# Delta-rule phase: decay-mask arithmetic moved from the Pool engine to the Vector engine, and a shorter lag between the scan and the substitution

A Trainium2 kernel in raw Bass, reviewed for correctness before it was run.

## The reference

~~~python
import math
import jax, jax.numpy as jnp
from jax import lax
import numpy as np
D_MODEL = 1024
BATCH = 1
SEQ = 1024
DEPTH = 2
CTX_LEN = 256
GRID_W = 64
N_MIXERS = 2
EPS = 1e-6
FN_EXPAND = 2
FN_WIDTH = FN_EXPAND * D_MODEL
FN_GROUPS = 8
FN_GROUP_DIM = FN_WIDTH // FN_GROUPS
DN_HEADS = 8
DN_DK = 128
DN_DV = 256
DN_QK_WIDTH = DN_HEADS * DN_DK
DN_V_WIDTH = DN_HEADS * DN_DV
DN_QKV_WIDTH = 2 * DN_QK_WIDTH + DN_V_WIDTH
DN_PROJ_WIDTH = DN_QKV_WIDTH + DN_V_WIDTH + 4 * DN_HEADS
DN_CONV = 3
DN_CHUNK = 64
N_FOURIER_LAYERS = (DEPTH + 1) // 2
N_DELTA_LAYERS = DEPTH // 2
kernel_name = "hybrid_fourier_gdn_prefix_backbone"
def rmsnorm(x, g):
    xf = x.astype(jnp.float32)
    y = xf * lax.rsqrt(jnp.mean(xf * xf, axis=-1, keepdims=True) + EPS)
    return (y * g.astype(jnp.float32)).astype(x.dtype)
def l2norm(x):
    return x * lax.rsqrt(jnp.sum(x * x, axis=-1, keepdims=True) + EPS)
def adaln(cond, w, b):
    m = jax.nn.silu(cond) @ w + b
    return jnp.split(m, 3, axis=-1)
def fourier_mix(h, w_in, w_grp, w_out):
    u, z = jnp.split(h @ w_in, 2, axis=-1)
    b_, l_ = u.shape[:2]
    u = u.reshape(b_, l_, FN_GROUPS, FN_GROUP_DIM).astype(jnp.float32)
    f = jnp.real(jnp.fft.fft2(u, axes=(1, 3), norm="ortho")).astype(h.dtype)
    f = jnp.einsum("blgc,gcd->blgd", f, w_grp).reshape(b_, l_, FN_WIDTH)
    return (f * jax.nn.silu(z)) @ w_out
def short_conv_silu(u, w, rows, cols):
    b_, l_, ch = u.shape
    y = lax.conv_general_dilated(
        u.reshape(b_, rows, cols, ch), w[:, :, None, :].astype(u.dtype),
        window_strides=(1, 1), padding="SAME",
        dimension_numbers=("NHWC", "HWIO", "NHWC"), feature_group_count=ch)
    return jax.nn.silu(y.reshape(b_, l_, ch))
def gated_delta_chunked(q, k, v, g, beta, s0, with_output):
    b_, h_, l_, dk = q.shape
    dv = v.shape[-1]
    c_ = DN_CHUNK
    n_ = l_ // c_
    q = q.reshape(b_, h_, n_, c_, dk)
    k = k.reshape(b_, h_, n_, c_, dk)
    v = v.reshape(b_, h_, n_, c_, dv)
    g = jnp.cumsum(g.reshape(b_, h_, n_, c_), axis=-1)
    beta = beta.reshape(b_, h_, n_, c_)
    lower = jnp.tril(jnp.ones((c_, c_), dtype=bool))
    strict = jnp.tril(jnp.ones((c_, c_), dtype=bool), -1)
    diff = g[..., :, None] - g[..., None, :]
    decay = jnp.where(lower, jnp.exp(jnp.where(lower, diff, 0.0)), 0.0)
    kb = k * beta[..., None]
    kk = jnp.einsum("bhnid,bhnjd->bhnij", kb, k)
    a_mat = jnp.eye(c_, dtype=q.dtype) + jnp.where(strict, kk * decay, 0.0)
    rhs = jnp.concatenate([v * beta[..., None], kb * jnp.exp(g)[..., None]], axis=-1)
    sol = lax.linalg.triangular_solve(a_mat, rhs, left_side=True, lower=True, unit_diagonal=True)
    u, w = sol[..., :dv], sol[..., dv:]
    g_last = g[..., -1]
    k_tail = k * jnp.exp(g_last[..., None] - g)[..., None]
    to_scan = lambda t: jnp.moveaxis(t, 2, 0)
    if with_output:
        qk = jnp.einsum("bhnid,bhnjd->bhnij", q, k) * decay
        q_head = q * jnp.exp(g)[..., None]
        xs = tuple(map(to_scan, (u, w, k_tail, g_last, q_head, qk)))
    else:
        xs = tuple(map(to_scan, (u, w, k_tail, g_last)))
    def step(state, xs_c):
        u_c, w_c, kt_c, gl_c = xs_c[:4]
        v_new = u_c - jnp.einsum("bhcd,bhde->bhce", w_c, state)
        s_next = state * jnp.exp(gl_c)[..., None, None] + jnp.einsum("bhcd,bhce->bhde", kt_c, v_new)
        if with_output:
            qh_c, qk_c = xs_c[4:]
            o = jnp.einsum("bhcd,bhde->bhce", qh_c, state) + jnp.einsum("bhij,bhje->bhie", qk_c, v_new)
            return s_next, o
        return s_next, None
    s_final, o = lax.scan(step, s0, xs)
    if with_output:
        o = jnp.moveaxis(o, 0, 2).reshape(b_, h_, l_, dv)
    return o, s_final
def delta_project(h, w_in, conv_w, a_log, dt_bias, rows, cols):
    b_, l_, _ = h.shape
    p = h @ w_in
    qkv, z, a, bb = jnp.split(p, [DN_QKV_WIDTH, DN_QKV_WIDTH + DN_V_WIDTH,
                                  DN_QKV_WIDTH + DN_V_WIDTH + 2 * DN_HEADS], axis=-1)
    qkv = short_conv_silu(qkv, conv_w, rows, cols).astype(jnp.float32)
    q, k, v = jnp.split(qkv, [DN_QK_WIDTH, 2 * DN_QK_WIDTH], axis=-1)
    q = l2norm(q.reshape(b_, l_, DN_HEADS, DN_DK)).transpose(0, 2, 1, 3) * (DN_DK ** -0.5)
    k = l2norm(k.reshape(b_, l_, DN_HEADS, DN_DK)).transpose(0, 2, 1, 3)
    v = v.reshape(b_, l_, DN_HEADS, DN_DV).transpose(0, 2, 1, 3)
    a = a.astype(jnp.float32).reshape(b_, l_, 2, DN_HEADS)
    bb = bb.astype(jnp.float32).reshape(b_, l_, 2, DN_HEADS)
    g = -jnp.exp(a_log.astype(jnp.float32)) * jax.nn.softplus(a + dt_bias.astype(jnp.float32))
    beta = jax.nn.sigmoid(bb)
    g = jnp.transpose(g, (2, 0, 3, 1))
    beta = jnp.transpose(beta, (2, 0, 3, 1))
    return q, k, v, z, g, beta
def delta_output(o, z, norm_g, w_out):
    b_, h_, l_, dv = o.shape
    o = o * lax.rsqrt(jnp.mean(o * o, axis=-1, keepdims=True) + EPS) * norm_g.astype(jnp.float32)
    o = o.transpose(0, 2, 1, 3).reshape(b_, l_, h_ * dv).astype(z.dtype)
    return (o * jax.nn.silu(z)) @ w_out
def delta_mix(h_lat, h_ctx, w_in, conv_w, a_log, dt_bias, norm_g, w_out, rows, ctx_output):
    b_ = h_lat.shape[0]
    ql, kl, vl, zl, gl, bl = delta_project(h_lat, w_in, conv_w, a_log, dt_bias, rows, GRID_W)
    qc, kc, vc, zc, gc, bc = delta_project(h_ctx, w_in, conv_w, a_log, dt_bias, 1, h_ctx.shape[1])
    s0 = jnp.zeros((b_, DN_HEADS, DN_DK, DN_DV), jnp.float32)
    o_lat = 0.0
    o_ctx = 0.0
    for d in range(2):
        f = (lambda t: jnp.flip(t, axis=2)) if d == 1 else (lambda t: t)
        oc, s_ctx = gated_delta_chunked(f(qc), f(kc), f(vc), f(gc[d]), f(bc[d]), s0, ctx_output)
        ol, _ = gated_delta_chunked(f(ql), f(kl), f(vl), f(gl[d]), f(bl[d]), s_ctx, True)
        o_lat = o_lat + f(ol)
        if ctx_output:
            o_ctx = o_ctx + f(oc)
    out_lat = delta_output(o_lat, zl, norm_g, w_out)
    out_ctx = delta_output(o_ctx, zc, norm_g, w_out) if ctx_output else None
    return out_lat, out_ctx
def setup_inputs(seed: int = 0) -> dict:
    key = jax.random.key(seed)
    ks = jax.random.split(key, 20)
    f32 = jnp.float32
    D = D_MODEL
    nrm = lambda k, shape, s: jax.random.normal(k, shape, f32) * s
    log_dt = jax.random.uniform(ks[15], (N_DELTA_LAYERS, 2, DN_HEADS), f32,
                                math.log(1e-3), math.log(1e-1))
    dt = jnp.exp(log_dt)
    return {
        "x": nrm(ks[0], (BATCH, SEQ, D), 1.0),
        "c": nrm(ks[1], (BATCH, D), 1.0),
        "ctx": nrm(ks[2], (BATCH, CTX_LEN, D), 1.0),
        "c_ctx": nrm(ks[3], (D,), 1.0),
        "mod_w": nrm(ks[4], (DEPTH, D, 3 * D), 0.5 * D ** -0.5),
        "mod_b": nrm(ks[5], (DEPTH, 3 * D), 0.01),
        "norm_g": 1.0 + nrm(ks[6], (DEPTH, D), 0.01),
        "final_g": 1.0 + nrm(ks[7], (D,), 0.01),
        "fn_w_in": nrm(ks[8], (N_FOURIER_LAYERS, D, 2 * FN_WIDTH), D ** -0.5),
        "fn_w_grp": nrm(ks[9], (N_FOURIER_LAYERS, FN_GROUPS, FN_GROUP_DIM, FN_GROUP_DIM), FN_GROUP_DIM ** -0.5),
        "fn_w_out": nrm(ks[10], (N_FOURIER_LAYERS, FN_WIDTH, D), FN_WIDTH ** -0.5),
        "dn_w_in": nrm(ks[11], (N_DELTA_LAYERS, D, DN_PROJ_WIDTH), D ** -0.5),
        "dn_conv": nrm(ks[12], (N_DELTA_LAYERS, DN_CONV, DN_CONV, DN_QKV_WIDTH), 1.0 / DN_CONV),
        "dn_a_log": jnp.log(jax.random.uniform(ks[13], (N_DELTA_LAYERS, 2, DN_HEADS), f32, 1.0, 16.0)),
        "dn_dt_bias": dt + jnp.log(-jnp.expm1(-dt)),
        "dn_norm_g": 1.0 + nrm(ks[14], (N_DELTA_LAYERS, DN_DV), 0.01),
        "dn_w_out": nrm(ks[16], (N_DELTA_LAYERS, DN_V_WIDTH, D), DN_V_WIDTH ** -0.5),
    }
def reference(x, c, ctx, c_ctx, mod_w, mod_b, norm_g, final_g, fn_w_in, fn_w_grp, fn_w_out,
              dn_w_in, dn_conv, dn_a_log, dn_dt_bias, dn_norm_g, dn_w_out):
    rows = x.shape[1] // GRID_W
    h_lat, h_ctx = x, ctx
    cond_lat = c[:, None, :]
    cond_ctx = c_ctx[None, None, :]
    for i in range(DEPTH):
        last = i == DEPTH - 1
        mixer = i % N_MIXERS
        j = i // N_MIXERS
        sh_l, sc_l, gt_l = adaln(cond_lat, mod_w[i], mod_b[i])
        n_lat = rmsnorm(h_lat, norm_g[i]) * (1.0 + sc_l) + sh_l
        need_ctx = (not last) or mixer == 1
        if need_ctx:
            sh_c, sc_c, gt_c = adaln(cond_ctx, mod_w[i], mod_b[i])
            n_ctx = rmsnorm(h_ctx, norm_g[i]) * (1.0 + sc_c) + sh_c
        if mixer == 0:
            out_lat = fourier_mix(n_lat, fn_w_in[j], fn_w_grp[j], fn_w_out[j])
            out_ctx = fourier_mix(n_ctx, fn_w_in[j], fn_w_grp[j], fn_w_out[j]) if not last else None
        else:
            out_lat, out_ctx = delta_mix(n_lat, n_ctx, dn_w_in[j], dn_conv[j], dn_a_log[j],
                                         dn_dt_bias[j], dn_norm_g[j], dn_w_out[j], rows,
                                         not last)
        h_lat = h_lat + gt_l * out_lat
        if not last:
            h_ctx = h_ctx + gt_c * out_ctx
    return rmsnorm(h_lat, final_g)
_drawn_inputs = setup_inputs
def setup_inputs(seed=0):
    import zlib
    import numpy as np
    out = dict(_drawn_inputs(seed))
    spreads = {}
    factors = {'ctx': 29.168,
     'c_ctx': 29.956,
     'mod_b': 5.865,
     'norm_g': 8.0,
     'final_g': 34.193,
     'dn_norm_g': 59.831}
    for name, (base, spread) in spreads.items():
        noise = np.random.default_rng([zlib.crc32(name.encode()), seed]).standard_normal(out[name].shape)
        drawn = base * np.exp(spread * noise) if base else spread * noise
        out[name] = __import__('jax').numpy.asarray(drawn.astype(out[name].dtype))
    for name, factor in factors.items():
        out[name] = (out[name] * factor).astype(out[name].dtype)
    return out
~~~

## The kernel before

This version passed the check below.

Parts that the change does not touch are left out, as marked.

~~~python
from contextlib import ExitStack
import numpy as np
import concourse.bass as bass
from concourse import mybir
F32 = mybir.dt.float32
I32 = mybir.dt.int32
F32R = mybir.dt.float32r
ACT = mybir.ActivationFunctionType
ALU = mybir.AluOpType
AXX = mybir.AxisListType.X
P = 128
D = 1024
KT = D // P
LAT, CTX = 1024, 256
TOK = LAT + CTX
NL, NC_ = LAT // P, CTX // P
NT = NL + NC_
HL, HC = LAT // 2, CTX // 2
GW = 64
GR = LAT // GW
EPS = 1e-6
FG, FD = 8, 256
FW = FG * FD
H, DK, DV = 8, 128, 256
BIG = -1.0e30
KB = 1024
def bcast(ap, shape):
    return ap.broadcast_to(shape)
class Core:
    def __init__(self, nc):
# ... lines 31 to 43 left out
        self.psum = nc.alloc_psum_tensor("psum", [P, 8 * 512], F32)
        dr = lambda n, s: nc.dram_tensor(n, s, F32, kind="Internal").ap()
# ... lines 46 to 52 left out
        self.v_d = dr("v_scr", (TOK, FW))
    def at(self, name, shape, kb, dt=F32):
        if name not in self.placed:
            self.placed[name] = self.nc.alloc_sbuf_tensor_at(name, shape, dt, offset=self.base + int(kb * KB))
        return self.placed[name]
def split_parts(eng, hi, lo, x, signal, value):
    eng.tensor_copy(hi, x).then_inc(signal, 1)
    eng.wait_ge(signal, value)
    return eng.tensor_tensor(lo, x, hi.bitcast(F32), ALU.subtract)
def product3(pe, out, w, x, start, stop):
    pe.matmul(out, w[0], x[0], start=start, stop=False)
    pe.matmul(out, w[0], x[1], start=False, stop=False)
    return pe.matmul(out, w[1], x[0], start=False, stop=stop)
def sems(nc, stack, kept=None):
    def sem(name):
        handle = stack.enter_context(nc.semaphore(name))
# ... lines 69 to 72 left out
COL_MODB, COL_G, COL_C, COL_CC, COL_DN = 0, 48, 64, 72, 80
# ... lines 74 to 79 left out
def input_phase(core, io):
# ... lines 81 to 103 left out
    NCH = 12
    with ExitStack() as st:
# ... lines 106 to 119 left out
        def _(sp):
            sp.dma_start(core.ident[:], io["ident"]).then_inc(id_in, 16)
            r = lambda a: a.rearrange("(n p) -> n p", p=P)
            for lo, src in ((COL_MODB, io["mod_b"].rearrange("l (n p) -> (l n) p", p=P)),
                            (COL_G, io["norm_g"].rearrange("l (n p) -> (l n) p", p=P)),
                            (COL_C, io["c"].rearrange("l (n p) -> (l n) p", p=P)),
                            (COL_CC, r(io["c_ctx"])),
                            (COL_DN, io["dn_norm_g"].rearrange("l (n p) -> (l n) p", p=P))):
                sp.dma_start(rows[lo:lo + src.shape[0], :], src).then_inc(rows_in, 16)
            xv = io["x"][0].rearrange("(n p) d -> p n d", p=P)
            sp.dma_start(xn[:, 0:4, :], xv[:, 0:4, :]).then_inc(x_in[0], 16)
# ... lines 131 to 178 left out
        def _(dve):
# ... lines 180 to 227 left out
            for k in range(KT):
                dve.wait_ge(nT_hi, k + 1)
                dve.tensor_tensor(nTl[:, k, :], nT[:, k, :], nTh[:, k, :].bitcast(F32), ALU.subtract)
            mod_chunks(8, 4)
        @block.gpsimd
        def _(pool):
            pool.wait_ge(fold_rdy, 1)
            pool.tensor_tensor(xm[:, 0:4, :], xn[:, 0:4, :], xm[:, 0:4, :], ALU.subtract).then_inc(odd_rdy, 1)
            pool.tensor_tensor(xm[:, 4, :], xn[:, 8, :], xm[:, 4, :], ALU.subtract).then_inc(odd_rdy, 1)
        @block.tensor
        def _(pe):
# ... lines 239 to 293 left out
def z_phase(core, io):
# ... lines 295 to 306 left out
    TILES = FW // P
    SET = [0, 1536]
    with ExitStack() as st:
# ... lines 310 to 335 left out
        def _(pe):
            with pe.Fori(0, TILES // 2) as i:
                for s in range(2):
                    pe.wait_ge(w_rdy, i * 2 + (s + 1))
                    pe.wait_ge(zs_rdy, i * 2 + (s + 1))
                    for lo, c in ((0, 512), (512, 512), (1024, 256)):
                        for k in range(KT):
                            last = product3(pe, psum[:, SET[s] + lo:SET[s] + lo + c], [q[:, k, :] for q in w[s]],
                                            [q[:, k, lo:lo + c] for q in n], k == 0, k == KT - 1)
                    last.then_inc(z_mm, 1)
                    pe.wait_ge(mz_in[s], i * 16 + 16)
# ... lines 347 to 369 left out
        def _(dve):
            dve.sem_inc(mz_rdy, 2)
            for k in range(KT):
                dve.tensor_copy(pqTh[:, k, :], pqT[:, k, :]).then_inc(pq_hi, 1)
                dve.wait_ge(pq_hi, k + 1)
                dve.tensor_tensor(pqTl[:, k, :], pqT[:, k, :], pqTh[:, k, :].bitcast(F32), ALU.subtract)
            with dve.Fori(0, TILES // 2) as i:
                for s in range(2):
# ... lines 378 to 387 left out
def fourier_phase(core, io):
# ... lines 389 to 404 left out
    PQ, EO, CW = 0, 1536, 3072
    LC = 1024 + 2 * HC
    with ExitStack() as st:
# ... lines 408 to 460 left out
        def _(pe):
# ... lines 462 to 471 left out
            def p_q(g, m):
                pe.wait_ge(w_rdy, g * 2 + (m + 1))
                pe.wait_ge(pq_rdy, g * 2 + (m + 1))
                for lo, n in ((0, 512), (512, 512), (1024, 256)):
                    for k in range(KT):
                        last = product3(pe, psum[:, PQ + lo:PQ + lo + n], [q[:, k, :] for q in w[m]],
                                        [q[:, k, lo:lo + n] for q in pqT], k == 0, k == KT - 1)
                last.then_inc(pq_mm, 1)
            def e_o(g, s, m):
# ... lines 481 to 483 left out
                pe.wait_ge(f_rdy, g * 2 + (m + 1))
                for t, off, lo, n in ((0, 0, 0, HL), (1, 512, HL, HL), (0, 1024, LAT, HC), (1, 1024 + HC, LAT + HC, HC),
                                      (0, LC, HL, 2), (0, LC + 2, LAT + HC, 2)):
                    for k in range(2):
                        last = product3(pe, psum[:, EO + off:EO + off + n], [q[:, t, k, m * P:(m + 1) * P] for q in csw[s]],
                                        [q[:, k, lo:lo + n] for q in pq[s]], k == 0, k == 1)
                last.then_inc(eo_mm, 1)
            def body(g, s, gi):
# ... lines 492 to 523 left out
        def _(dve):
            dve.sem_inc(f_rdy, 1)
            dve.sem_inc(y_rdy, 2)
            def low_part(x, parts):
                return dve.tensor_tensor(parts[1], x, parts[0].bitcast(F32), ALU.subtract)
            def out(g, m):
                dve.wait_ge(es_rdy, g * 2 + (m + 1))
                for o, lo, L in ((512, 0, LAT), (1024 + HC, HL, CTX)):
                    t0, h = (0 if L == LAT else LAT), L // 2
                    for op, dst in ((ALU.subtract, f[:, m, t0 + 1:t0 + h]), (ALU.add, f[:, m, t0 + L - 1:t0 + h:-1])):
                        last = dve.tensor_tensor(dst, es[:, m, lo + 1:lo + h], psum[:, EO + o + 1:EO + o + h], op)
                last.then_inc(f_rdy, 1)
                dve.wait_ge(f_rdy, g * 2 + (m + 2))
# ... lines 537 to 559 left out
def output_phase(core, io, layer):
# ... lines 561 to 585 left out
    with ExitStack() as st:
# ... lines 587 to 723 left out
        def _(pool):
            def body(n, s, i, c):
                pool.wait_ge(t_free, n + 3)
                pool.sem_inc(core.carried, 1)
                hi, lo = (q[:, :, bass.ts(n, P)] for q in n1)
                pool.tensor_copy(hi, nf[s][:]).then_inc(hi_rdy, 1)
                pool.wait_ge(hi_rdy, n + 1)
                pool.tensor_tensor(lo, nf[s][:], hi.bitcast(F32), ALU.subtract).then_inc(n1_rdy, 1)
            if not last_layer:
                pool.sem_inc(n1_rdy, 2)
                tiles_loop(pool, body)
def project_phase(core, io):
# ... lines 736 to 739 left out
    PADR, PADC = GR + 2, GW + 2
    NPAD = PADR * PADC + CTX + 2
# ... lines 742 to 761 left out
    QO, KO, VO, ZO, AO = 0, D, 2 * D, 2 * D + FW, 2 * D + 2 * FW
# ... lines 763 to 765 left out
    SET = [0, 1536]
    FULL, LATO = ((0, 512), (512, 512), (1024, 256)), ((0, 512), (512, 512))
    with ExitStack() as st:
# ... lines 769 to 785 left out
        T = {"q": 0, "k": 2, "qT": 5, "v0": 7, "kT": 10, "v1": 13}
        NB = 16
# ... lines 788 to 835 left out
        def _(pe):
            pe.wait_ge(misc_in, 64)
            pe.wait_ge(wab_hi, 2)
            for lo, n in FULL:
                for k in range(KT):
                    last = product3(pe, psum[0:32, lo:lo + n], [q[:, k, :] for q in wabs], [q[:, k, lo:lo + n] for q in n1],
                                    k == 0, k == KT - 1)
            last.then_inc(abT_mm, 1)
# ... lines 844 to 852 left out
            with pe.Fori(0, H) as hh:
                def product(j, groups):
                    pe.wait_ge(w_rdy, hh * 6 + (j + 1))
                    pe.wait_ge(evac, hh * 6 + (j + 1))
                    for lo, n in groups:
                        for k in range(KT):
                            last = product3(pe, psum[:, SET[j % 2] + lo:SET[j % 2] + lo + n],
                                            [q[:, k, :] for q in w[j % 2]], [q[:, k, lo:lo + n] for q in n1],
                                            k == 0, k == KT - 1)
                    last.then_inc(mm, 1)
# ... lines 863 to 893 left out
        def _(act):
# ... lines 895 to 906 left out
            with act.Fori(0, H) as hh:
# ... lines 908 to 930 left out
                act.wait_ge(taps_used, hh + 1)
                for j, lo in ((0, hh), (1, hh + 8), (2, hh * 2 + 16), (3, hh * 2 + 17)):
                    last = act.activation(cwh[:, j, :], cw[:, bass.ds(lo, 1), :].rearrange("p a n -> p (a n)"), ACT.Copy)
                last.then_inc(taps, 1)
                cm = lambda t: t[:].rearrange("p (t c) -> p t c", c=P)
# ... lines 936 to 976 left out
        def _(dve):
# ... lines 978 to 984 left out
            ga = psum[:, 0:320].rearrange("p (n c) -> p n c", c=32)
            dt = ab[:, 0, :].unsqueeze(1).broadcast_to([P, NT, 16])
            n = [0]
            def link(ins):
# ... lines 989 to 991 left out
            link(dve.tensor_copy(gw[3][:], ga[:, :, 16:32]))
            link(dve.tensor_tensor(gw[0][:], ga[:, :, 0:16], dt, ALU.add))
            link(dve.tensor_scalar(gw[1][:], gw[0][:], -1.0, None, ALU.mult))
            link(dve.tensor_tensor(gw[1][:], gw[1][:], gw[0][:], ALU.max))
# ... lines 996 to 1009 left out
            with dve.Fori(0, H) as hh:
                NV = 8 + 3 * 10
# ... lines 1012 to 1030 left out
                        if j and t in (4, 5):
                            last = dve.scalar_tensor_tensor(ac, c[:, t - 3:t - 3 + CTX], tap(t), ac, ALU.mult, ALU.add)
                            chain(last)
                    return last
                def norm(j, x, tiles, scale):
                    nb = (tiles + 3) // 4
                    dve.wait_ge(sq_rdy, hh * 5 + (2 if j == 0 else 5))
                    dve.reduce_sum(ssq[:, j, 2, 0:tiles], sq[:, 0:tiles, :], AXX).then_inc(red, 1)
                    dve.wait_ge(red, hh * 4 + (2 * j + 1))
                    dve.tensor_scalar(ssq[:, j, 0, 0:tiles], ssq[:, j, 2, 0:tiles], EPS, 1.0 / scale ** 2, ALU.add, ALU.mult).then_inc(var, 1)
                    dve.wait_ge(std, hh * 2 + (j + 1))
                    dve.reciprocal(ssq[:, j, 2, 0:tiles], ssq[:, j, 1, 0:tiles]).then_inc(red, 1)
                    dve.wait_ge(red, hh * 4 + (2 * j + 2))
                    dve.wait_ge(tfree, hh * NB + (2 + T["qk"[j]] + nb))
                    dve.tensor_tensor(x[:], x[:], ssq[:, j, 2, 0:tiles].unsqueeze(2).broadcast_to([P, tiles, P]),
                                      ALU.mult).then_inc(nrm, 1)
                dve.wait_ge(taps, hh + 1)
                convolve(0).then_inc(conv, 1)
                convolve(1).then_inc(conv, 1)
                norm(0, qt, NL, DK ** -0.5)
                convolve(2).then_inc(conv, 1)
                norm(1, kt, NT, 1.0)
                convolve(3).then_inc(conv, 1)
                dve.wait_ge(conv, hh * 4 + 4)
                dve.sem_inc(taps_used, 1)
                assert at[0] == NV
class Steps:
    def __init__(self, names):
        self.names = names.split()
        self.n = len(self.names)
    def done(self, step, name):
        return step * self.n + (self.names.index(name) + 1)
NB = 32
TOP = (5, 6)
SUBST = " ".join(f"m{k} a{k}" for k in range(NB - 1))
PE_EV = Steps("gb gp kk0 kk1 kk2 kk3 " + " ".join(f"rp{r}" for r in range(NB // 2)) + " x5 d5 t5 x6 t6 "
              + " ".join(f"{w}{p}" for w in ("ks", "vn", "o", "su") for p in range(4)))
ACT_EV = Steps("eg el tl dt hi tt x5 x6 vn0 vn1 vn2 vn3")
DVE_EV = Steps("gps td gm na0 na1 na2 na3 pt lo " + SUBST + " tr tu5 tt5 tt6 "
               + " ".join(f"{w}{p}" for w in ("r", "oa", "su") for p in range(4)))
POOL_EV = Steps("gc gms db bc z qg kg kta")
def delta_phase(core, io):
    nc, psum, ident = core.nc, core.psum, core.ident
    o = core.at("o", [P, NL, FW], 0)
    per = lambda n, shape, kb, dt=F32: [core.at(f"{n}_{d}", shape, 64 + 60 * d + kb, dt) for d in range(2)]
    S = per("S", [P, H, DV], 0)
    kq = per("kq", [P, H, 2, P], 8)
    kk = per("kk", [P, H, P], 16)
    v = per("v", [P, H, DV], 20)
    T = per("T", [P, H, P], 28)
    TT = per("TT", [P, H, P], 32)
    X = per("X", [P, H, P], 36)
    nA = per("nA", [P, H, P], 40)
    DT = per("DT", [P, H, P], 44)
    EG = per("EG", [P, H, P], 48)
    QG = per("QG", [P, H, P], 52)
    R = per("R", [P, H, NB], 56)
    tmp = per("tmp", [P, H, NB], 57)
    ahi = per("ahi", [P, H, NB], 58, F32R)
    alo = per("alo", [P, H, NB], 59, F32R)
    U = core.at("U", [P, 2, P], 184)
    NM = core.at("NM", [P, 2, P], 185)
    lm = core.at("lm", [P, 2, 2, 64], 186, I32)
    sel = core.at("sel", [P, NB, P], 187, F32R)
    selst = core.at("selst", [P, NB, P], 0)
    eye = core.at("eye", [P, NB], 203)
    small = lambda n, k: [core.at(f"{n}_{d}", [P, H], 203.125 + (2 * k + d) / 32) for d in range(2)]
    gc, bc, nb, gps, td, tl, el = (small(n, k) for k, n in enumerate(("gc", "bc", "nb", "gps", "td", "tl", "el")))
    kT_v = core.kT_d.rearrange("h p (n t) -> n p h t", t=P)
    qT_v = core.qT_d.rearrange("h p (n t) -> n p h t", t=P)
    k_v = core.k_d.rearrange("(n p) (h c) -> n p h c", p=P, h=H)
    v_v = core.v_d.rearrange("(n p) (h c) -> n p h c", p=P, h=H)
    LAST = (P - 1, 0)
    b3 = lambda a: a[:].unsqueeze(2).broadcast_to([P, H, P])
    quad = [slice(NB * q, NB * (q + 1)) for q in range(4)]
    def half(t, l, which):
# ... lines 1107 to 1112 left out
    with ExitStack() as st:
# ... lines 1114 to 1116 left out
        pe_done = [sem("pe_fwd"), sem("pe_bwd")]
        act_done = [sem("act_fwd"), sem("act_bwd")]
        dve_done = [sem("dve_fwd"), sem("dve_bwd")]
        pool_done = [sem("pool_fwd"), sem("pool_bwd")]
        block = st.enter_context(nc.Block())
        def bank(d, b):
# ... lines 1123 to 1154 left out
        def _(sp):
# ... lines 1156 to 1159 left out
            def load_kq(a):
                if not a.first:
                    sp.wait_ge(pe_done[a.d], PE_EV.done(a.step - 1, "kk3"))
                    sp.wait_ge(pool_done[a.d], POOL_EV.done(a.step - 1, "kg"))
                sp.dma_start(kq[a.d][:, :, 0, :], kT_v[a.chunk]).then_inc(kT_in[a.d], 16)
                if a.lat:
# ... lines 1166 to 1180 left out
        def _(pe):
            def decays(a):
                d = a.d
                pe.wait_ge(pool_done[d], POOL_EV.done(a.step, "gc"))
                if not a.first:
                    pe.wait_ge(dve_done[d], DVE_EV.done(a.step - 1, "su3"))
                for h in range(H):
                    last = pe.matmul(bank(d, h // 4)[:, (h % 4) * P:(h % 4 + 1) * P],
                                     gc[d][:, h:h + 1].broadcast_to([P, P]), U[:, d, :], start=True, stop=True)
                last.then_inc(pe_done[d], 1)
                pe.matmul(bank(d, 2)[:, 0:H], U[:, d, :], gc[d][:], start=True, stop=True).then_inc(pe_done[d], 1)
            def products(a):
                d = a.d
                pe.wait_ge(kT_in[d], a.step * 16 + 16)
                if a.lat:
                    pe.wait_ge(qT_in[d], a.step * 16 - 16)
                pe.wait_ge(act_done[d], ACT_EV.done(a.step, "el"))
                for p in range(4):
                    for h in (2 * p, 2 * p + 1):
# ... lines 1200 to 1205 left out
                    last.then_inc(pe_done[d], 1)
            def replicate(a, r):
                d = a.d
                if r == 0:
                    pe.wait_ge(dve_done[d], DVE_EV.done(a.step, "lo"))
                if r >= 4:
                    pe.wait_ge(dve_done[d], DVE_EV.done(a.step, f"a{2 * (r - 4) + 1}"))
                for k in (2 * r, 2 * r + 1):
                    if k == NB - 1:
# ... lines 1215 to 1220 left out
            def double(a, l):
                d, xc = a.d, a.d
                if l == 5:
                    pe.wait_ge(dve_done[d], DVE_EV.done(a.step, "tr"))
                    pe.wait_ge(act_done[d], ACT_EV.done(a.step, "tt"))
                else:
                    pe.wait_ge(dve_done[d], DVE_EV.done(a.step, "tt5"))
                for h in range(H):
                    last = pe.matmul(packed(bank(d, 0), l)[:, h], nA[d][:, h, :], half(T[d], l, xc)[:, h], start=True, stop=True)
                last.then_inc(pe_done[d], 1)
                pe.wait_ge(act_done[d], ACT_EV.done(a.step, f"x{l}"))
                if l == 5:
                    for h in range(H):
# ... lines 1234 to 1238 left out
            def scan(a, n):
# ... lines 1240 to 1242 left out
                if n < 4:
                    if n == 0:
                        pe.wait_ge(pool_done[d], POOL_EV.done(a.step, "kg"))
                        pe.wait_ge(dve_done[d], DVE_EV.done(a.step, "tt6"))
                        if a.first:
                            pe.wait_ge(init_rdy, 1)
                    for h in heads:
                        last = pe.matmul(out(h), EG[d][:, h, :], S[d][:, h, :], start=True, stop=True)
                elif n < 8:
                    pe.wait_ge(dve_done[d], DVE_EV.done(a.step, f"r{p}"))
                    for h in heads:
                        last = pe.matmul(out(h), TT[d][:, h, :], v[d][:, h, :], start=True, stop=True)
                elif n < 12:
                    if not a.lat:
                        if p == 3:
                            pe.wait_ge(pe_done[d], PE_EV.done(a.step, "vn3"))
                            pe.sem_inc(pe_done[d], 4)
                        return
                    pe.wait_ge(pool_done[d], POOL_EV.done(a.step, "qg"))
                    pe.wait_ge(act_done[d], ACT_EV.done(a.step, f"vn{p}"))
                    for h in heads:
                        pe.matmul(out(h), QG[d][:, h, :], S[d][:, h, :], start=True, stop=False)
                        last = pe.matmul(out(h), DT[d][:, h, :], v[d][:, h, :], start=False, stop=True)
                else:
                    pe.wait_ge(pool_done[d], POOL_EV.done(a.step, "kta"))
                    if a.lat:
                        pe.wait_ge(dve_done[d], DVE_EV.done(a.step, f"oa{p}"))
                    else:
                        pe.wait_ge(act_done[d], ACT_EV.done(a.step, f"vn{p}"))
                    for h in heads:
                        last = pe.matmul(out(h), kk[d][:, h, :], v[d][:, h, :], start=True, stop=True)
                last.then_inc(pe_done[d], 1)
            def start(a):
                pe.wait_ge(tab_in, 64)
                pe.wait_ge(sel_rdy, 1)
                decays(a)
                products(a)
            def half_step(a, other, nxt):
                for t in range(20):
                    if t < 16 and other is not None:
                        scan(other, t)
                    if t >= 4:
                        replicate(a, t - 4)
                if nxt is not None:
                    decays(nxt)
                double(a, 5)
                if nxt is not None:
                    products(nxt)
                double(a, 6)
            def end(a):
                for t in range(16):
                    scan(a, t)
            all_halves(pe, half_step, start, end)
        @block.scalar
        def _(act):
            def decays(a):
                d = a.d
                gb = psum[:, 2048 * d:2048 * d + 1024].rearrange("p (h c) -> p h c", h=H)
                act.wait_ge(dve_done[d], DVE_EV.done(a.step, "gm"))
                act.activation(EG[d][:], gb, ACT.Exp).then_inc(act_done[d], 1)
                act.activation(el[d][:].unsqueeze(2), gb[:, :, LAST[d]:LAST[d] + 1], ACT.Exp).then_inc(act_done[d], 1)
                act.activation(tl[d][:], td[d][:], ACT.Exp).then_inc(act_done[d], 1)
                act.wait_ge(pool_done[d], POOL_EV.done(a.step, "gms"))
                act.activation(DT[d][:], nA[d][:], ACT.Exp).then_inc(act_done[d], 1)
            def high_parts(a):
                d = a.d
                act.wait_ge(dve_done[d], DVE_EV.done(a.step, "na3"))
                for q in quad:
                    last = act.activation(ahi[d][q], nA[d][q, :, q], ACT.Copy)
                last.then_inc(act_done[d], 1)
            def to_TT(a):
                d = a.d
                act.wait_ge(dve_done[d], DVE_EV.done(a.step, f"a{NB - 2}"))
                act.wait_ge(pool_done[d], POOL_EV.done(a.step, "z"))
                for q in quad:
                    last = act.activation(TT[d][q, :, q], R[d][q], ACT.Copy)
                last.then_inc(act_done[d], 1)
            def x_out(a, l):
                d = a.d
                act.wait_ge(pe_done[d], PE_EV.done(a.step, f"x{l}"))
                act.activation(half(X[d], l, d), packed(bank(d, 0), l), ACT.Copy).then_inc(act_done[d], 1)
            def v_new(a, p):
                d = a.d
                act.wait_ge(pe_done[d], PE_EV.done(a.step, f"vn{p}"))
                for h in (2 * p, 2 * p + 1):
                    last = act.activation(v[d][:, h, :], head2(d, p)[:, h % 2, :], ACT.Copy, scale=bc[d][:, h:h + 1])
                last.then_inc(act_done[d], 1)
            def half_step(a, other, nxt):
                high_parts(a)
                if other is not None:
                    for p in range(4):
                        v_new(other, p)
                to_TT(a)
                if nxt is not None:
                    decays(nxt)
                x_out(a, 5)
                x_out(a, 6)
            def end(a):
                for p in range(4):
                    v_new(a, p)
            act.wait_ge(tab_in, 64)
            act.activation(sel[:], selst[:], ACT.Copy).then_inc(sel_rdy, 1)
            act.wait_ge(init_rdy, 1)
            all_halves(act, half_step, decays, end)
        @block.vector
        def _(dve):
            for d in (0, 1):
                dve.memset(X[d][:], 0.0)
                dve.memset(S[d][:], 0.0)
            dve.wait_ge(sel_rdy, 1)
            dve.memset(o[:], 0.0).then_inc(init_rdy, 1)
            dve.wait_ge(init_rdy, 1)
            dve.wait_ge(nm_rdy, 1)
            def decays(a):
                d, sig = a.d, dve_done[a.d]
                gb = psum[:, 2048 * d:2048 * d + 1024].rearrange("p (h c) -> p h c", h=H)
                dve.wait_ge(pe_done[d], PE_EV.done(a.step, "gp"))
                dve.tensor_copy(gps[d][:], bank(d, 2)[:, 0:H]).then_inc(sig, 1)
                dve.wait_ge(sig, DVE_EV.done(a.step, "gps"))
                dve.tensor_tensor(td[d][:], gb[:, :, LAST[d]], gps[d][:], ALU.subtract).then_inc(sig, 1)
                dve.tensor_tensor(nA[d][:], gb, NM[:, d, :].unsqueeze(1).broadcast_to([P, H, P]), ALU.add).then_inc(sig, 1)
            def products(a):
                d, sig = a.d, dve_done[a.d]
                dve.wait_ge(pool_done[d], POOL_EV.done(a.step, "db"))
                for p in range(4):
                    dve.wait_ge(pe_done[d], PE_EV.done(a.step, f"kk{p}"))
                    hs = slice(2 * p, 2 * p + 2)
                    dve.tensor_tensor(nA[d][:, hs, :], head2(d, p)[:, :, 0:P], nA[d][:, hs, :], ALU.mult).then_inc(sig, 1)
                    if a.lat:
                        last = dve.tensor_tensor(DT[d][:, hs, :], head2(d, p)[:, :, P:2 * P], DT[d][:, hs, :], ALU.mult)
                if a.lat:
                    last.then_inc(sig, 1)
                else:
                    dve.wait_ge(sig, DVE_EV.done(a.step, "na3"))
                    dve.sem_inc(sig, 1)
            def low_parts(a):
                d = a.d
                dve.wait_ge(act_done[d], ACT_EV.done(a.step, "hi"))
                for q in quad:
                    last = dve.tensor_tensor(alo[d][q], nA[d][q, :, q], ahi[d][q].bitcast(F32), ALU.subtract)
                last.then_inc(dve_done[d], 1)
            def substitute(a, r):
                d, sig = a.d, dve_done[a.d]
                dve.wait_ge(pe_done[d], PE_EV.done(a.step, f"rp{r}"))
                for k in (2 * r, 2 * r + 1):
                    if k == NB - 1:
                        continue
                    if k:
                        dve.wait_ge(sig, DVE_EV.done(a.step, f"a{k - 1}"))
                    else:
                        dve.wait_ge(pool_done[d], POOL_EV.done(a.step, "z"))
                    j = k if d == 0 else NB - 1 - k
                    i = slice(j + 1, NB) if d == 0 else slice(0, j)
                    n = NB - 1 - k
                    row = head2(d, r % 4)[:, k % 2, :].rearrange("p (h i) -> p h i", h=H)[:, :, i]
                    dve.tensor_tensor(tmp[d][:, :, 0:n], row, R[d][:, :, j:j + 1].broadcast_to([P, H, n]), ALU.mult).then_inc(sig, 1)
                    dve.wait_ge(sig, DVE_EV.done(a.step, f"m{k}"))
                    dve.tensor_tensor(R[d][:, :, i], R[d][:, :, i], tmp[d][:, :, 0:n], ALU.add).then_inc(sig, 1)
            def to_T(a):
                d, sig = a.d, dve_done[a.d]
                dve.wait_ge(sig, DVE_EV.done(a.step, f"a{NB - 2}"))
                for q in quad:
                    last = dve.transpose(T[d][q, :, q], R[d][q])
                last.then_inc(sig, 1)
            def merge(a, l):
                d, sig = a.d, dve_done[a.d]
                xc, tc = d, 1 - d
                if l == 5:
                    dve.wait_ge(pe_done[d], PE_EV.done(a.step, "d5"))
                    dve.sem_inc(core.carried, 1)
                    dve.copy_predicated(half(T[d], l, xc), mask(l, 1 - d), packed(bank(d, 1), l)).then_inc(sig, 1)
                dve.wait_ge(pe_done[d], PE_EV.done(a.step, f"t{l}"))
                dve.sem_inc(core.carried, 1)
                dve.copy_predicated(half(TT[d], l, tc), mask(l, d), packed(bank(d, 2), l)).then_inc(sig, 1)
            def scan(a, n):
                d, p, sig = a.d, n % 4, dve_done[a.d]
                hs = slice(2 * p, 2 * p + 2)
                if n < 4:
                    if n == 0:
                        dve.wait_ge(v_in[d], a.step * 16 + 16)
                    dve.wait_ge(pe_done[d], PE_EV.done(a.step, f"ks{p}"))
                    dve.tensor_tensor(v[d][:, hs, :], v[d][:, hs, :], head2(d, p), ALU.subtract).then_inc(sig, 1)
                elif 8 <= n < 12:
                    if a.lat:
                        dve.wait_ge(pe_done[d], PE_EV.done(a.step, f"o{p}"))
                        oc = o[:, bass.ds(a.chunk, 1), 512 * p:512 * p + 512].rearrange("p a c -> p (a c)")
                        dve.tensor_tensor(oc, oc, bank(d, p), ALU.add).then_inc(sig, 1)
                    elif p == 3:
                        dve.wait_ge(sig, DVE_EV.done(a.step, "r3"))
                        dve.sem_inc(sig, 4)
                elif n >= 12:
                    dve.wait_ge(pe_done[d], PE_EV.done(a.step, f"su{p}"))
                    if n == 12:
                        dve.wait_ge(act_done[d], ACT_EV.done(a.step, "el"))
                    for h in (2 * p, 2 * p + 1):
                        last = dve.scalar_tensor_tensor(S[d][:, h, :], S[d][:, h, :], el[d][:, h:h + 1],
                                                        head2(d, p)[:, h % 2, :], ALU.mult, ALU.add)
                    last.then_inc(sig, 1)
            def start(a):
                decays(a)
                products(a)
            def half_step(a, other, nxt):
                for t in range(20):
                    if t < 16 and other is not None:
                        scan(other, t)
                    if t == 3:
                        low_parts(a)
                    if t >= 4:
                        substitute(a, t - 4)
                to_T(a)
                if nxt is not None:
                    decays(nxt)
                merge(a, 5)
                if nxt is not None:
                    products(nxt)
                merge(a, 6)
            def end(a):
                for t in range(16):
                    scan(a, t)
            all_halves(dve, half_step, start, end)
        @block.gpsimd
        def _(pool):
            pool.wait_ge(tab_in, 64)
            pool.tensor_scalar(NM[:], U[:], -1.0, -BIG, ALU.add, ALU.mult).then_inc(nm_rdy, 1)
            def chunk_cols(a, dst, src):
                return pool.tensor_copy(dst[a.d][:], src[:, bass.ds(a.chunk, 1), 8 * a.d:8 * a.d + 8].rearrange("p a h -> p (a h)"))
            def decays(a):
                d, sig = a.d, pool_done[a.d]
                if not a.first:
                    pool.wait_ge(pe_done[d], PE_EV.done(a.step - 1, "gp"))
                chunk_cols(a, gc, core.gtok)
                chunk_cols(a, nb, core.nbeta).then_inc(sig, 1)
                pool.wait_ge(dve_done[d], DVE_EV.done(a.step, "gm"))
                pool.tensor_tensor(nA[d][:], nA[d][:], b3(gps[d]), ALU.subtract).then_inc(sig, 1)
                pool.wait_ge(act_done[d], ACT_EV.done(a.step, "dt"))
                pool.tensor_tensor(nA[d][:], DT[d][:], b3(nb[d]), ALU.mult).then_inc(sig, 1)
            def half_step(a, other, nxt):
                d, sig = a.d, pool_done[a.d]
                if not a.first:
                    pool.wait_ge(pe_done[d], PE_EV.done(a.step - 1, "su3"))
                chunk_cols(a, bc, core.beta).then_inc(sig, 1)
                pool.memset(T[d][:], 0.0)
                pool.memset(TT[d][:], 0.0)
                pool.tensor_copy(R[d][:], eye[:].unsqueeze(1).broadcast_to([P, H, NB])).then_inc(sig, 1)
                pool.wait_ge(kT_in[d], a.step * 16 + 16)
                if a.lat:
                    pool.wait_ge(qT_in[d], a.step * 16 - 16)
                    pool.tensor_tensor(QG[d][:], kq[d][:, :, 1, :], EG[d][:], ALU.mult).then_inc(sig, 1)
                    pool.wait_ge(sig, POOL_EV.done(a.step, "qg"))
                else:
                    pool.wait_ge(sig, POOL_EV.done(a.step, "z"))
                    pool.sem_inc(sig, 1)
                pool.tensor_tensor(EG[d][:], kq[d][:, :, 0, :], EG[d][:], ALU.mult).then_inc(sig, 1)
                pool.wait_ge(k_in[d], a.step * 16 + 16)
                pool.tensor_tensor(kk[d][:], kk[d][:], b3(tl[d]), ALU.mult).then_inc(sig, 1)
                if nxt is not None:
                    decays(nxt)
            all_halves(pool, half_step, decays, lambda a: None)
def gate_phase(core, io):
    nc, psum, ident = core.nc, core.psum, core.ident
    o = core.at("o", [P, NL, FW], 0)
    zt = [core.at(f"zt{s}", [P, LAT], 192 + 4 * s) for s in range(2)]
    sq = [core.at(f"sq_g{s}", [P, FW], 64 + 8 * s) for s in range(2)]
    mg = [core.at(f"mg{q}", [P, KT, 256], 80 + 8 * q) for q in range(4)]
    y = core.at("y2", [P, 16, LAT], 64)
    wo = core.at("wo_last", [P, 16, D], 128)
    st_ = core.at("st_g", [P, 3, NL * H], 200)
    cols = core.cols
# ... lines 1511 to 1513 left out
    with ExitStack() as st:
# ... lines 1515 to 1520 left out
        NCT = 16
# ... lines 1522 to 1585 left out
def tables():
# ... lines 1587 to 1593 left out
    t["alt_row"] = np.concatenate([np.tile(alt, 4) / LAT ** 0.5, alt / CTX ** 0.5])[None]
# ... lines 1595 to 1611 left out
def program(nc, io):
    with ExitStack() as st:
        core = Core(nc)
        core.carried = st.enter_context(nc.semaphore("carried"))
# ... lines 1616 to 1623 left out
INPUTS = ("x", "c", "ctx", "c_ctx", "mod_w", "mod_b", "norm_g", "final_g", "fn_w_in", "fn_w_grp", "fn_w_out",
          "dn_w_in", "dn_conv", "dn_a_log", "dn_dt_bias", "dn_norm_g", "dn_w_out")
def kernel(**inputs):
# ... lines 1627 to 1634 left out
    io = {n: nc.dram_tensor(f"in_{n}", a.shape, mybir.dt.from_np(a.dtype), kind="ExternalInput").ap() for n, a in arrays.items()}
    io["out"] = nc.dram_tensor("out", (1, LAT, D), F32, kind="ExternalOutput").ap()
# ... lines 1637 to 1640 left out
~~~

## The change

The change takes the two [128, 8×128] decay operations, the subtraction of the per-token cumulative gate and the product with the negated beta, off the slow Pool engine and runs them on the Vector engine beside the other decay work. The event tables move `gms` and `db` from `POOL_EV` to `DVE_EV`, and the waits on them follow. It also replaces the fixed offset of four slots between one direction's scan and the other direction's substitution with `LAG = 2`, so each half step has 18 slots instead of 20.

~~~diff
--- before.py
+++ after.py
@@ -1059,17 +1059,18 @@
         self.names = names.split()
         self.n = len(self.names)
     def done(self, step, name):
         return step * self.n + (self.names.index(name) + 1)
+LAG = 2
 NB = 32
 TOP = (5, 6)
 SUBST = " ".join(f"m{k} a{k}" for k in range(NB - 1))
 PE_EV = Steps("gb gp kk0 kk1 kk2 kk3 " + " ".join(f"rp{r}" for r in range(NB // 2)) + " x5 d5 t5 x6 t6 "
               + " ".join(f"{w}{p}" for w in ("ks", "vn", "o", "su") for p in range(4)))
 ACT_EV = Steps("eg el tl dt hi tt x5 x6 vn0 vn1 vn2 vn3")
-DVE_EV = Steps("gps td gm na0 na1 na2 na3 pt lo " + SUBST + " tr tu5 tt5 tt6 "
+DVE_EV = Steps("gps td gm gms db na0 na1 na2 na3 pt lo " + SUBST + " tr tu5 tt5 tt6 "
                + " ".join(f"{w}{p}" for w in ("r", "oa", "su") for p in range(4)))
-POOL_EV = Steps("gc gms db bc z qg kg kta")
+POOL_EV = Steps("gc bc z qg kg kta")
 def delta_phase(core, io):
     nc, psum, ident = core.nc, core.psum, core.ident
     o = core.at("o", [P, NL, FW], 0)
     per = lambda n, shape, kb, dt=F32: [core.at(f"{n}_{d}", shape, 64 + 60 * d + kb, dt) for d in range(2)]
@@ -1277,13 +1278,13 @@
                 pe.wait_ge(sel_rdy, 1)
                 decays(a)
                 products(a)
             def half_step(a, other, nxt):
-                for t in range(20):
+                for t in range(16 + LAG):
                     if t < 16 and other is not None:
                         scan(other, t)
-                    if t >= 4:
-                        replicate(a, t - 4)
+                    if t >= LAG:
+                        replicate(a, t - LAG)
                 if nxt is not None:
                     decays(nxt)
                 double(a, 5)
                 if nxt is not None:
@@ -1301,9 +1302,9 @@
                 act.wait_ge(dve_done[d], DVE_EV.done(a.step, "gm"))
                 act.activation(EG[d][:], gb, ACT.Exp).then_inc(act_done[d], 1)
                 act.activation(el[d][:].unsqueeze(2), gb[:, :, LAST[d]:LAST[d] + 1], ACT.Exp).then_inc(act_done[d], 1)
                 act.activation(tl[d][:], td[d][:], ACT.Exp).then_inc(act_done[d], 1)
-                act.wait_ge(pool_done[d], POOL_EV.done(a.step, "gms"))
+                act.wait_ge(dve_done[d], DVE_EV.done(a.step, "gms"))
                 act.activation(DT[d][:], nA[d][:], ACT.Exp).then_inc(act_done[d], 1)
             def high_parts(a):
                 d = a.d
                 act.wait_ge(dve_done[d], DVE_EV.done(a.step, "na3"))
@@ -1360,11 +1361,16 @@
                 dve.tensor_copy(gps[d][:], bank(d, 2)[:, 0:H]).then_inc(sig, 1)
                 dve.wait_ge(sig, DVE_EV.done(a.step, "gps"))
                 dve.tensor_tensor(td[d][:], gb[:, :, LAST[d]], gps[d][:], ALU.subtract).then_inc(sig, 1)
                 dve.tensor_tensor(nA[d][:], gb, NM[:, d, :].unsqueeze(1).broadcast_to([P, H, P]), ALU.add).then_inc(sig, 1)
+                dve.wait_ge(sig, DVE_EV.done(a.step, "gm"))
+                dve.tensor_tensor(nA[d][:], nA[d][:], b3(gps[d]), ALU.subtract).then_inc(sig, 1)
+                dve.wait_ge(pool_done[d], POOL_EV.done(a.step, "gc"))
+                dve.wait_ge(act_done[d], ACT_EV.done(a.step, "dt"))
+                dve.tensor_tensor(nA[d][:], DT[d][:], b3(nb[d]), ALU.mult).then_inc(sig, 1)
             def products(a):
                 d, sig = a.d, dve_done[a.d]
-                dve.wait_ge(pool_done[d], POOL_EV.done(a.step, "db"))
+                dve.wait_ge(sig, DVE_EV.done(a.step, "db"))
                 for p in range(4):
                     dve.wait_ge(pe_done[d], PE_EV.done(a.step, f"kk{p}"))
                     hs = slice(2 * p, 2 * p + 2)
                     dve.tensor_tensor(nA[d][:, hs, :], head2(d, p)[:, :, 0:P], nA[d][:, hs, :], ALU.mult).then_inc(sig, 1)
@@ -1441,15 +1447,15 @@
             def start(a):
                 decays(a)
                 products(a)
             def half_step(a, other, nxt):
-                for t in range(20):
+                for t in range(16 + LAG):
                     if t < 16 and other is not None:
                         scan(other, t)
-                    if t == 3:
+                    if t == LAG - 1:
                         low_parts(a)
-                    if t >= 4:
-                        substitute(a, t - 4)
+                    if t >= LAG:
+                        substitute(a, t - LAG)
                 to_T(a)
                 if nxt is not None:
                     decays(nxt)
                 merge(a, 5)
@@ -1471,12 +1477,8 @@
                 if not a.first:
                     pool.wait_ge(pe_done[d], PE_EV.done(a.step - 1, "gp"))
                 chunk_cols(a, gc, core.gtok)
                 chunk_cols(a, nb, core.nbeta).then_inc(sig, 1)
-                pool.wait_ge(dve_done[d], DVE_EV.done(a.step, "gm"))
-                pool.tensor_tensor(nA[d][:], nA[d][:], b3(gps[d]), ALU.subtract).then_inc(sig, 1)
-                pool.wait_ge(act_done[d], ACT_EV.done(a.step, "dt"))
-                pool.tensor_tensor(nA[d][:], DT[d][:], b3(nb[d]), ALU.mult).then_inc(sig, 1)
             def half_step(a, other, nxt):
                 d, sig = a.d, pool_done[a.d]
                 if not a.first:
                     pool.wait_ge(pe_done[d], PE_EV.done(a.step - 1, "su3"))
~~~

## The check

The check is the build for the chip, then a run in the instruction-level simulator with its race detector on. The run must end, and the outputs must be finite and agree with the reference within bounds. The ways it can end:

A. it passes
B. a data race: two accesses to the same memory (SBUF, PSUM or DRAM) that nothing orders, a PSUM bank conflict among them
C. a semaphore race: a wait that different increments can meet, or an increment or clear that is not ordered with a wait and can change what the wait sees
D. deadlock or hang: instructions wait on each other for ever, whether the build finds the cycle, the simulator stops, or the run times out
E. NaN or inf turns up in an output or on the way
F. wrong values: finite, but they differ from the reference by more than the check allows
G. a read of memory that was never written or still holds another tile's data, or an access out of bounds
H. the build refuses the kernel: no space, an operand or instruction that the hardware rules do not allow, or a check of the builder such as low-precision accumulation
I. the chip stops the program with an error

## The review, before the run

**Event counts.** `DVE_EV` now reads `gps td gm gms db na0 …`. DVE `decays` increments in exactly that order, and `products` follows with `na*` and `pt`. `POOL_EV` is `gc bc z qg kg kta`, and Pool makes one increment for each: `gc` in `decays`, the other five in `half_step`, with `sem_inc(sig, 1)` for `qg` on context chunks. Every visible user of `gms` and `db` was moved. Counts are safe.

**New Vector operations.** `nA - gps` follows `wait_ge(sig, … "gm")`. ACT's `DT = Exp(nA)` waits for `gms`. `nA = DT * nb` waits for Pool `gc` (raised by the `nb` copy) and ACT `dt`. `products` waits for `db`. This chain is safe.

**PSUM.** `gm` is still the Vector engine's last read of the `gb` banks. ACT waits for `gm`, and PE `products` waits for ACT `el`, so the banks are free before the `kk` products write them. Each direction keeps its own four banks. Safe.

**LAG = 2.** PE `replicate(a, 0)` at t=2 waits for `lo`. DVE issues `low_parts` at t=1, needing only ACT `hi`, which ACT issues first in its half step. For r ≥ 4, PE at slot r+2 waits for `a{2(r-4)+1}`, produced by DVE at slot r-2. The scan waits point the same way. DVE's new wait on `dt` sits after `to_T(a)`. ACT reaches `decays(nxt)` after `to_TT(a)`, whose inputs are already done. No cycle.

**EG and tl on Pool.** This deserves the least trust. ACT writes `EG[d]` and `tl[d]` in its `decays`. Pool reads both in `half_step`:
- `pool.tensor_tensor(QG[d][:], kq[d][:, :, 1, :], EG[d][:], ALU.mult)`
- the in-place `EG[d] = kq * EG[d]`
- `kk[d] * b3(tl[d])`

Before the change, Pool ran `pool.wait_ge(act_done[d], ACT_EV.done(a.step, "dt"))` in `decays(a)`. ACT raises `dt` after `eg`, `el` and `tl`, so that one wait also covered these later reads. The change deletes it with the arithmetic.

Pool's remaining waits for step s are:
- PE `gp` and `su3`, both of step s-1
- the DMA counts `kT_in`, `qT_in` and `k_in`
- its own semaphore

The visible part of `load_kq` waits only for step s-1 events (`kk3`, `kg`). None of these visible waits depends on ACT's work in step s, so nothing visible orders ACT's `EG` write before Pool's read and rewrite.

The first step makes it concrete. ACT does not start `decays` until `init_rdy`, which follows the `sel` copy and `dve.memset(o[:], 0.0)` of 8×2048 = 16384 elements per partition. At one element per cycle and 0.96 GHz that memset alone takes about 17 µs. Pool has only the `NM` operation, a few 8-column copies, two 1024-element memsets, a 256-element copy and the `kT` load before it touches `EG`. Pool would multiply old bytes, then ACT would overwrite the product, and PE's `ks` matmuls would use unmultiplied `EG`. Later steps have the same opening: Pool can proceed from PE `su3` of s-1, while ACT needs the DVE state update, new `gb` matmuls and `gm`.

**nb reuse.** The Vector engine now reads `nb`, while Pool rewrites it after only PE `gp` of the previous step. In steady state, PE `su3` of the other direction follows a wait on `lo`, which orders it. In the opening half steps `not a.first` skips that wait, so the second chunk's `nb` copy can overtake the first chunk's `db`. This is a second unordered pair.

**Shapes, dtypes, numerics.** The operands, fp32 dtypes and formulas are those Pool used, all in SBUF from partition 0. No build concern.

The wrong numbers would follow from the same missing order, and the race detector should name the unordered pair first. Stale or unwritten `EG` bytes leave a little for E and G.

Chances: A 4%, B 87%, C 1%, D 1%, E 2%, F 3%, G 1%, H 1%, I 0%.

Forecast: B

## The result

The version read memory that it had not written, or went out of bounds.

~~~text
RuntimeError: Attempt to read data for sbuf tensor EG_0_4728 (id: 125) accessed memory that's potentially conflicting with
  - wo_2709 (line 56, 
~~~

## The repair

A later version passed the same check. Against the failing version:

~~~diff
--- before.py
+++ after.py
@@ -1480,18 +1480,19 @@
                 chunk_cols(a, nb, core.nbeta).then_inc(sig, 1)
             def half_step(a, other, nxt):
                 d, sig = a.d, pool_done[a.d]
                 if not a.first:
                     pool.wait_ge(pe_done[d], PE_EV.done(a.step - 1, "su3"))
                 chunk_cols(a, bc, core.beta).then_inc(sig, 1)
                 pool.memset(T[d][:], 0.0)
                 pool.memset(TT[d][:], 0.0)
                 pool.tensor_copy(R[d][:], eye[:].unsqueeze(1).broadcast_to([P, H, NB])).then_inc(sig, 1)
+                pool.wait_ge(act_done[d], ACT_EV.done(a.step, "dt"))
                 pool.wait_ge(kT_in[d], a.step * 16 + 16)
                 if a.lat:
                     pool.wait_ge(qT_in[d], a.step * 16 - 16)
                     pool.tensor_tensor(QG[d][:], kq[d][:, :, 1, :], EG[d][:], ALU.mult).then_inc(sig, 1)
                     pool.wait_ge(sig, POOL_EV.done(a.step, "qg"))
                 else:
                     pool.wait_ge(sig, POOL_EV.done(a.step, "z"))
                     pool.sem_inc(sig, 1)
                 pool.tensor_tensor(EG[d][:], kq[d][:, :, 0, :], EG[d][:], ALU.mult).then_inc(sig, 1)
~~~

## Why

The failing read is of `EG[0]`, the forward direction's decay factors. ACT writes them with `act.activation(EG[d][:], gb, ACT.Exp)`. Pool reads them in `half_step`, and on context chunks that read is `pool.tensor_tensor(EG[d][:], kq[d][:, :, 0, :], EG[d][:], ALU.mult)`.

Before the change, Pool's `decays(a)` held `pool.wait_ge(act_done[d], ACT_EV.done(a.step, "dt"))`. `ACT_EV` is `eg el tl dt …`, so at step 0 that wait asks for 4, reached only after `EG`, `el`, `tl` and `DT` are written. It stood in front of the `nA` product, but it also covered Pool's later reads of `EG` and `tl`. The change moved the arithmetic to the Vector engine and the wait went with it.

At step 0 Pool then has little to wait for:
- `not a.first` skips the PE waits on `gp` and `su3`.
- The `bc` copy, two memsets and the `R` copy need no ACT result.
- `kT_in` needs only the first load.

ACT cannot start `decays` until `init_rdy`. That follows the `sel` copy and the 16384-element memset of `o`. ACT's first write of `EG` also waits for `gm`, which the Vector engine issues after that memset. Pool therefore reaches `EG[0]` before its first write.

`core.at` places tensors of different phases at chosen offsets. `EG_0` lies at 64 + 48 = 112 KB from the base, and the phase's visible memsets cover `X`, `S`, `o`, `T` and `TT`, not `EG`. The bytes there still belonged to an earlier tensor, hence `EG_0_4728` against `wo_2709`. The message's "line 56" is, by the printed line count, the allocation inside `at`.

The message is cut and names no reader. The code narrows it: `EG_0` can hold another tensor's bytes only before its first write. PE's `ks` matmuls wait for Pool's `kg`. The `QG` product runs only on `a.lat`, and the wait value `a.step * 16 - 16` shows that step 0 is not one. The `kg` product remains.

The repair adds one line, the same `dt` wait, in `half_step` before both uses of `EG` and the use of `tl`. It cures the order on every step and does not merely quiet the check. Placed after `z`, it lets the clears run early, and no cycle arises, since ACT issues a step's `dt` ahead of that step's `to_TT`, the one that waits for `z`.

If the half steps alternate directions, as their arguments suggest (`all_halves` is left out), the line also settles the opening reuse of `nb`. ACT reaches the other direction's `dt` only after `high_parts` has waited for `na3`, which follows `db`.

`LAG`, the moved event names and the Vector operations are untouched by the repair and passed with it, so they are not the fault. Whether the race detector would also have reported `EG`, `tl` or `nb` in the failing version is not settled, because the run stopped first.

## On a chip

Yes, it could do harm (not run on a chip): Pool could multiply stale bytes, or ACT could overwrite Pool's product afterwards, and the `ks` matmuls would then use wrong factors with nothing to signal it. This rests on the code and on the Trainium skill's "Trainium Architecture — The Big Picture", which says engines run in parallel and that unsynchronised access to the same memory is a real hazard.

## The review in hindsight

The review named the cause and the deleted line: "that one wait also covered these later reads". It also worked out that Pool reaches `EG` first at step 0. It chose B, and the run ended in G.

The step that went wrong is "the race detector should name the unordered pair first". That order of checks was assumed.

The review's own timing pointed the other way. If Pool reads before ACT's first write, the second access of the pair has not happened yet, while the read itself already touches bytes that `EG` never owned. The simulator refuses such a read on the spot. Two things in the code suggest that the bytes are foreign: `core.at` overlays phases at chosen offsets, and the opening memsets leave `EG` out. The 1% given to G did not follow from "Pool would multiply old bytes".

Its remark on `nb` in the opening half steps was sound reasoning, but no run confirms it.

## What to carry to other kernels

When work moves from one engine to another, list every later instruction on the old engine that relied on the waits being deleted, not only the instruction the wait stood next to. Here the wait on the late event `dt` also covered the producer's earlier results counted in order on the same semaphore, `eg` and `tl` among them. In the first trip, where `not a.first` waits are skipped, ask what the buffer holds before its first write: with overlaid allocations a missing order can show up as a read of another tensor's bytes.
